# A change to a kernel

A Trainium2 kernel in Tile. Each change is traced through the code before it is run; then its result is given, and at the end why.

## The inputs

From the reference program:

~~~python
D_MODEL = 1024
BATCH = 1
SEQ = 512
DEPTH = 2
SSM_WIDTH = D_MODEL
MLSTM_WIDTH = D_MODEL
MIX_WIDTH = SSM_WIDTH + MLSTM_WIDTH
SSM_GROUP = 16
SSM_GROUPS = SSM_WIDTH // SSM_GROUP
SSM_STATE = 64
MLSTM_HEADS = 4
MLSTM_HEAD_DIM = MLSTM_WIDTH // MLSTM_HEADS
CONV_WIDTH = 4
MLSTM_CHUNK = 64
IN_COLS = 2 * SSM_WIDTH + 3 * MLSTM_WIDTH
EPS = 1e-6
kernel_name = "hybrid_s5_mlstm_parallel_heads"
_first_inputs = setup_inputs
_narrow_inputs = setup_inputs
~~~

The reference program's inputs, by name, type and shape:

~~~text
x: float32 [1, 512, 1024]
c: float32 [1, 1024]
norm_gain: float32 [2, 1024]
w_mod: float32 [2, 1024, 3072]
b_mod: float32 [2, 3072]
w_in: float32 [2, 1024, 5120]
ssm_lambda_re: float32 [2, 64, 64]
ssm_lambda_im: float32 [2, 64, 64]
ssm_log_dt: float32 [2, 64]
ssm_b_re: float32 [2, 64, 64, 16]
ssm_b_im: float32 [2, 64, 64, 16]
ssm_c_re: float32 [2, 64, 16, 64]
ssm_c_im: float32 [2, 64, 16, 64]
ssm_d: float32 [2, 1024]
ssm_w_glu: float32 [2, 1024, 1024]
ssm_b_glu: float32 [2, 1024]
ssm_out_gain: float32 [2, 1024]
m_conv_w: float32 [2, 4, 1024]
m_conv_b: float32 [2, 1024]
m_wq: float32 [2, 4, 256, 256]
m_wk: float32 [2, 4, 256, 256]
m_wv: float32 [2, 4, 256, 256]
m_w_gates: float32 [2, 3072, 8]
m_b_igate: float32 [2, 4]
m_b_fgate: float32 [2, 4]
m_norm_gain: float32 [2, 1024]
m_skip: float32 [2, 1024]
w_out: float32 [2, 2048, 1024]
final_gain: float32 [1024]
~~~

## The kernel

This version passes the check below. Parts that the changes do not touch are left out, as marked.

~~~python
import math
from contextlib import ExitStack
import concourse.bass as bass
import concourse.tile as tile
from concourse import mybir
from concourse._compat import with_exitstack
from concourse.masks import make_identity
F32 = mybir.dt.float32
F32R = mybir.dt.float32r
I32 = mybir.dt.int32
AF = mybir.ActivationFunctionType
ALU = mybir.AluOpType
PSUM = bass.MemoryType.PSUM
DRAM = bass.MemoryType.DRAM
P = 128
D = 1024
T = 512
KT = D // P
NL = 2
H = 4
DH = 256
G = 64
NS = 64
CG = 16
LCH = 8
NCH = T // LCH
EPS = 1e-6
_VEC = [("norm_gain", 8), ("b_mod", 24), ("b_glu", 8), ("out_gain", 8), ("conv_w", 32),
        ("conv_b", 8), ("m_gain", 8), ("skip", 8), ("final_gain", 8)]
VO = {}
_o = 0
for _n, _w in _VEC:
    VO[_n] = _o
    _o += _w
NV = _o
NM = 23
NW = 3
NY = 4
NSS = 11
@with_exitstack
def hybrid_trunk(ctx: ExitStack, tc: tile.TileContext, xT, c_col, vecs, w_mod, w_in, w_glu, w_out,
                 wqkv, wqkvT, wg, gb, s5p, s5b, s5c, s5d, outT, dbg=None):
    nc = tc.nc
    V, S, PE, GP, SY = nc.vector, nc.scalar, nc.tensor, nc.gpsimd, nc.sync
    const = ctx.enter_context(tc.tile_pool(name="const", bufs=1))
    mp = ctx.enter_context(tc.tile_pool(name="mp", bufs=NM))
    wp = ctx.enter_context(tc.tile_pool(name="wp", bufs=NW))
    yp = ctx.enter_context(tc.tile_pool(name="yp", bufs=NY))
    sp = ctx.enter_context(tc.tile_pool(name="sp", bufs=NSS))
    big = ctx.enter_context(tc.tile_pool(name="big", bufs=1))
    small = ctx.enter_context(tc.tile_pool(name="small", bufs=2))
    pp = ctx.enter_context(tc.tile_pool(name="pp", bufs=3, space=PSUM))
    pq = ctx.enter_context(tc.tile_pool(name="pq", bufs=4, space=PSUM))
    pg = ctx.enter_context(tc.tile_pool(name="pg", bufs=1, space=PSUM))
    dr = ctx.enter_context(tc.tile_pool(name="dr", bufs=1, space=DRAM))
    ctx.enter_context(tc.manual_schedule(engines={mybir.EngineType.SP, mybir.EngineType.PE}))
    ld = nc.sync.dma_start
    sto = nc.scalar.dma_start
    def mt(shape, dt=F32, name="m"):
        return mp.tile(shape, dt, tag="m", name=name)
    def wraw(shape, name):
        return wp.tile(shape, F32, tag="wr", name=name)
    def whl(shape, name):
        return (wp.tile(shape, F32R, tag="wh", name="wh_" + name),
                wp.tile(shape, F32R, tag="wl", name="wl_" + name))
    def sw_(shape, name):
        return sp.tile(shape, F32, tag="sw", bufs=3, name=name)
    def st_(shape, dt=F32, name="s"):
        return sp.tile(shape, dt, tag="s", name=name)
    def ptile(shape, name="q"):
        return pq.tile(shape, F32, tag="q", name=name)
    def r32(ap):
        return ap.bitcast(F32)
    def split(hi, lo, src, eng=None):
        S.activation(out=hi, in_=src, func=AF.Copy)
        (eng or V).tensor_tensor(out=lo, in0=src, in1=r32(hi), op=ALU.subtract)
    def rsqrt(out, x, shape):
        y = out
        V.tensor_scalar(out=y.bitcast(I32), in0=x.bitcast(I32), scalar1=-0.5,
                        scalar2=1597463007.0, op0=ALU.mult, op1=ALU.add)
        t = small.tile(shape, F32, tag="rs_t", name="rs_t")
        for _ in range(3):
            V.tensor_tensor(out=t, in0=y, in1=y, op=ALU.mult)
            V.scalar_tensor_tensor(out=t, in0=t, scalar=-0.5, in1=x, op0=ALU.mult, op1=ALU.mult)
            V.scalar_tensor_tensor(out=y, in0=t, scalar=1.5, in1=y, op0=ALU.add, op1=ALU.mult)
    ident = const.tile([P, P], F32, name="ident")
    make_identity(nc, ident)
    zeros = const.tile([P, T], F32, name="zeros")
    V.memset(zeros, 0.0)
    ones = const.tile([P, 2], F32, name="ones")
    V.memset(ones, 1.0)
    inv_d = const.tile([P, 1], F32, name="inv_d")
    V.memset(inv_d, 1.0 / D)
    sgn = const.tile([P, 1], F32, name="sgn")
    V.memset(sgn[0:64], -1.0)
    V.memset(sgn[64:128], 1.0)
    maskneg = const.tile([P, P], F32, name="maskneg")
    V.memset(maskneg, 0.0)
    GP.affine_select(out=maskneg, in_=maskneg, pattern=[[1, P]], base=0, channel_multiplier=-1,
                     compare_op=ALU.is_ge, fill=-1e30)
    onehot = const.tile([H, H, P], F32, name="onehot")
    V.tensor_copy(out=onehot, in_=ident[0:H, 0:H].unsqueeze(2).to_broadcast([H, H, P]))
    vec = const.tile([P, NL, NV], F32, name="vec")
    ld(out=vec, in_=vecs.rearrange("l p v -> p l v"))
    ccol = const.tile([P, KT], F32, name="ccol")
    ld(out=ccol, in_=c_col)
    gbt = const.tile([H, NL, 2], F32, name="gbt")
    ld(out=gbt, in_=gb.rearrange("l h t -> h l t"))
    spar = const.tile([P, NL, 3, G], F32, name="spar")
    ld(out=spar, in_=s5p.rearrange("l p t g -> p l t g"))
    def vcol(l, name, i):
        o = VO[name] + i
        return vec[:, l, o:o + 1]
    sc_t = const.tile([P, KT], F32, name="sc_t")
    S.activation(out=sc_t, in_=ccol, func=AF.Tanh, scale=0.5)
    silc = const.tile([P, KT], F32, name="silc")
    V.scalar_tensor_tensor(out=silc, in0=sc_t, scalar=1.0, in1=ccol, op0=ALU.add, op1=ALU.mult)
    V.tensor_scalar(out=silc, in0=silc, scalar1=0.5, scalar2=None, op0=ALU.mult)
    hb_glu = const.tile([P, NL, KT], F32, name="hb_glu")
    hskip = const.tile([P, NL, KT], F32, name="hskip")
    hgain = const.tile([P, NL, KT], F32, name="hgain")
    for dst, nm in ((hb_glu, "b_glu"), (hskip, "skip"), (hgain, "out_gain")):
        V.tensor_scalar(out=dst, in0=vec[:, :, VO[nm]:VO[nm] + KT], scalar1=0.5, scalar2=None,
                        op0=ALU.mult)
    Cp = [dr.tile([P, G, P], F32, name=f"Cp{l}") for l in range(NL)]
    K2 = [dr.tile([CG, G, 2 * LCH - 1, CG], F32, name=f"K2{l}") for l in range(NL)]
    Ud = [dr.tile([LCH, D, NCH], F32, name=f"Ud{l}") for l in range(NL)]
    Yd = [dr.tile([LCH, D, NCH], F32, name=f"Yd{l}") for l in range(NL)]
    Gd = [dr.tile([2, D, T], F32, name=f"Gd{l}") for l in range(NL)]
    X1 = dr.tile([D, T], F32, name="X1")
    a8r = const.tile([P, NL, 2, 32], F32, name="a8r")
    a8i = const.tile([P, NL, 2, 32], F32, name="a8i")
    def s5_params(l):
        cnt = [0]
        tmp = [mt([P, 16, G], name="part0"), st_([P, 8, G], name="part1")]
        def w_():
            cnt[0] += 1
            i = cnt[0] - 1
            return tmp[i // 16][:, i % 16]
        pw_ = mt([P, 2, G, 8], name="pw")
        tw = mt([P, 2, G, 8], name="tw")
        t0 = small.tile([P, 2, G], F32, tag="t0", name="t0")
        lre, lim, ldt = spar[:, l, 0], spar[:, l, 1], spar[:, l, 2]
        dt, mag, ph, n, sn, cs, ar, ai = (w_() for _ in range(8))
        S.activation(out=dt, in_=ldt, func=AF.Exp)
        V.tensor_tensor(out=mag, in0=lre, in1=dt, op=ALU.mult)
        S.activation(out=mag, in_=mag, func=AF.Exp)
        V.tensor_tensor(out=ph, in0=lim, in1=dt, op=ALU.mult)
        magic = 1.5 * 2.0 ** 23
        V.tensor_scalar(out=n, in0=ph, scalar1=1.0 / (2 * math.pi), scalar2=magic,
                        op0=ALU.mult, op1=ALU.add)
        V.tensor_scalar(out=n, in0=n, scalar1=magic, scalar2=None, op0=ALU.subtract)
# ... lines 153 to 157 left out
        V.tensor_scalar(out=ph, in0=ph, scalar1=0.5, scalar2=None, op0=ALU.mult)
        S.activation(out=cs, in_=ph, func=AF.Abs)
        V.tensor_scalar(out=cs, in0=cs, scalar1=-1.0, scalar2=math.pi / 2, op0=ALU.mult, op1=ALU.add)
        S.activation(out=sn, in_=ph, func=AF.Sin)
        S.activation(out=cs, in_=cs, func=AF.Sin)
        V.tensor_tensor(out=ai, in0=sn, in1=cs, op=ALU.mult)
        V.scalar_tensor_tensor(out=ai, in0=ai, scalar=2.0, in1=mag, op0=ALU.mult, op1=ALU.mult)
        V.tensor_tensor(out=sn, in0=sn, in1=sn, op=ALU.mult)
        V.tensor_scalar(out=sn, in0=sn, scalar1=-2.0, scalar2=1.0, op0=ALU.mult, op1=ALU.add)
        V.tensor_tensor(out=ar, in0=sn, in1=mag, op=ALU.mult)
# ... lines 168 to 170 left out
        V.tensor_copy(out=pr[:, :, 1], in_=ar)
        V.tensor_copy(out=pi[:, :, 1], in_=ai)
        u = st_([P, G, 8], name="pu")
        def cmul(orr, oi, xr, xi, yr, yi, uu):
            V.tensor_tensor(out=orr, in0=xr, in1=yr, op=ALU.mult)
            V.tensor_tensor(out=uu, in0=xi, in1=yi, op=ALU.mult)
            V.tensor_tensor(out=orr, in0=orr, in1=uu, op=ALU.subtract)
            V.tensor_tensor(out=oi, in0=xr, in1=yi, op=ALU.mult)
            V.tensor_tensor(out=uu, in0=xi, in1=yr, op=ALU.mult)
            V.tensor_tensor(out=oi, in0=oi, in1=uu, op=ALU.add)
# ... lines 181 to 196 left out
        V.tensor_tensor(out=den, in0=lre, in1=lre, op=ALU.mult)
        V.tensor_tensor(out=t, in0=lim, in1=lim, op=ALU.mult)
        V.tensor_tensor(out=den, in0=den, in1=t, op=ALU.add)
        V.reciprocal(out=den, in_=den)
        V.tensor_scalar(out=am, in0=ar, scalar1=-1.0, scalar2=None, op0=ALU.add)
        V.tensor_tensor(out=cr, in0=am, in1=lre, op=ALU.mult)
        V.tensor_tensor(out=t, in0=ai, in1=lim, op=ALU.mult)
        V.tensor_tensor(out=cr, in0=cr, in1=t, op=ALU.add)
        V.tensor_tensor(out=cr, in0=cr, in1=den, op=ALU.mult)
        V.tensor_tensor(out=ci, in0=ai, in1=lre, op=ALU.mult)
        V.tensor_tensor(out=t, in0=am, in1=lim, op=ALU.mult)
        V.tensor_tensor(out=ci, in0=ci, in1=t, op=ALU.subtract)
        V.tensor_tensor(out=ci, in0=ci, in1=den, op=ALU.mult)
        wr, wi = st_([P, G, 8], name="wr"), st_([P, G, 8], name="wi")
        def arrange(o1, o2, xr, xi):
            V.tensor_copy(out=o1[0:64], in_=xr[0:64])
            V.tensor_scalar(out=o1[64:128], in0=xi[64:128], scalar1=-1.0, scalar2=None, op0=ALU.mult)
            V.tensor_scalar(out=o2[0:64], in0=xi[0:64], scalar1=-1.0, scalar2=None, op0=ALU.mult)
            V.tensor_scalar(out=o2[64:128], in0=xr[64:128], scalar1=-1.0, scalar2=None, op0=ALU.mult)
# ... lines 216 to 218 left out
        shp = [P, G, 8]
        cmul(wr, wi, pr, pi, c1r.unsqueeze(2).to_broadcast(shp), c1i.unsqueeze(2).to_broadcast(shp), u)
        arrange(tw[:, 0], tw[:, 1], wr, wi)
        V.tensor_scalar(out=pi, in0=pi, scalar1=sgn, scalar2=None, op0=ALU.mult)
        return pw_, t0, tw
    def zero_k2(l):
        z = zeros[0:CG, 0:(LCH - 1) * CG]
        sto(out=K2[l][:, :, 0:LCH - 1, :].rearrange("c g k d -> c g (k d)"),
                     in_=z.unsqueeze(1).to_broadcast([CG, G, (LCH - 1) * CG]))
    GB = 8
    def s5_in_prep(l, pw_, t0, bws):
        kt = mt([P, G, CG], name="kt")
        for b in range(G // GB):
            gs = slice(b * GB, b * GB + GB)
            bt_in = st_([P, 2, GB, CG], name="bt_in")
            ld(out=bt_in, in_=s5b[l, :, :, gs, :])
            ct_in = st_([P, 2, GB, CG], name="ct_in")
            ld(out=ct_in, in_=s5c[l, :, :, gs, :])
            shp = [P, GB, LCH, CG]
            bt = mt(shp, name="bt")
            bu = mt(shp, name="bu")
            V.tensor_tensor(out=bt, in0=pw_[:, 0, gs, :].unsqueeze(3).to_broadcast(shp),
                            in1=bt_in[:, 0].unsqueeze(2).to_broadcast(shp), op=ALU.mult)
            V.tensor_tensor(out=bu, in0=pw_[:, 1, gs, :].unsqueeze(3).to_broadcast(shp),
                            in1=bt_in[:, 1].unsqueeze(2).to_broadcast(shp), op=ALU.mult)
            V.tensor_tensor(out=bt, in0=bt, in1=bu, op=ALU.add)
            c0 = small.tile([P, GB, CG], F32, tag="c0", name="c0")
            c0u = small.tile([P, GB, CG], F32, tag="c0u", name="c0u")
            shc = [P, GB, CG]
            V.tensor_tensor(out=c0, in0=t0[:, 0, gs].unsqueeze(2).to_broadcast(shc), in1=ct_in[:, 0], op=ALU.mult)
            V.tensor_tensor(out=c0u, in0=t0[:, 1, gs].unsqueeze(2).to_broadcast(shc), in1=ct_in[:, 1], op=ALU.mult)
            V.tensor_tensor(out=c0, in0=c0, in1=c0u, op=ALU.add)
            kps = ptile([P, GB, CG], "kps")
            for g in range(GB):
                PE.matmul(kps[:, g, :], lhsT=bt[:, g].rearrange("p k c -> p (k c)"),
                          rhs=c0[:, g, :], start=True, stop=True)
            S.activation(out=kt[:, gs, :], in_=kps, func=AF.Copy)
            bp = mt([P, GB, P], name="bp")
            for hf in range(2):
                tp = ptile([P, 4, P], "tp")
                for g in range(4):
                    PE.transpose(tp[:, g, :], bt[:, 4 * hf + g].rearrange("p k c -> p (k c)"), ident)
                S.activation(out=bp[:, 4 * hf:4 * hf + 4, :], in_=tp, func=AF.Copy)
            bws.append(bp)
            if b == G // GB - 1:
                dd = small.tile([CG, G], F32, tag="dd", name="dd")
                ld(out=dd, in_=s5d[l])
                ddg = mt([CG, G, CG], name="ddg")
                V.tensor_tensor(out=ddg, in0=dd.unsqueeze(2).to_broadcast([CG, G, CG]),
                                in1=ident[0:CG, 0:CG].unsqueeze(1).to_broadcast([CG, G, CG]), op=ALU.mult)
                V.tensor_tensor(out=kt[0:CG], in0=kt[0:CG], in1=ddg, op=ALU.add)
                for tau in range(LCH):
                    sto(out=K2[l][:, :, LCH - 1 + tau, :], in_=kt[tau * CG:(tau + 1) * CG])
            yield
    def s5_out_prep(l, tw):
        for b in range(G // GB):
            gs = slice(b * GB, b * GB + GB)
            ct_in = st_([P, 2, GB, CG], name="ct_in2")
            ld(out=ct_in, in_=s5c[l, :, :, gs, :])
            shp = [P, GB, LCH, CG]
            cw = yp.tile(shp, F32, tag="y", name="cp")
            cu = yp.tile(shp, F32, tag="y", name="cu")
            GP.tensor_tensor(out=cw, in0=tw[:, 0, gs, :].unsqueeze(3).to_broadcast(shp),
                             in1=ct_in[:, 0].unsqueeze(2).to_broadcast(shp), op=ALU.mult)
            GP.tensor_tensor(out=cu, in0=tw[:, 1, gs, :].unsqueeze(3).to_broadcast(shp),
                             in1=ct_in[:, 1].unsqueeze(2).to_broadcast(shp), op=ALU.mult)
            GP.tensor_tensor(out=cw, in0=cw, in1=cu, op=ALU.add)
            sto(out=Cp[l][:, gs, :], in_=cw.rearrange("p g k c -> p g (k c)"))
            yield
    def s5_out_w(l, b):
        gs = slice(b * GB, b * GB + GB)
        cw = mt([P, GB, P], name="cw")
        ld(out=cw, in_=Cp[l][:, gs, :])
        dw = mt([P, GB, P], name="dw")
        for u in range(LCH):
            ld(out=dw[u * CG:(u + 1) * CG],
               in_=K2[l][:, gs, u:u + LCH, :].rearrange("c g k d -> c g (k d)"))
        return cw, dw
    modc = const.tile([P, NL, 24], F32, name="modc")
    def mod_part(l, part):
        acc = mt([P, D], name="macc")
        for k in range(KT):
            wt = wraw([P, D], "wmod")
            ld(out=wt, in_=w_mod[l, k * P:(k + 1) * P, part * D:(part + 1) * D])
            if k == 0:
                V.tensor_scalar(out=acc, in0=wt, scalar1=silc[:, 0:1], scalar2=None, op0=ALU.mult)
            else:
                V.scalar_tensor_tensor(out=acc, in0=wt, scalar=silc[:, k:k + 1], in1=acc,
                                       op0=ALU.mult, op1=ALU.add)
            if k == KT - 1:
                ps = ptile([P, KT], "mps")
                for m in range(KT):
                    PE.matmul(ps[:, m:m + 1], lhsT=acc[:, m * P:(m + 1) * P], rhs=ones[:, 0:1],
                              start=True, stop=True)
                o = VO["b_mod"] + part * KT
                V.tensor_tensor(out=modc[:, l, part * KT:(part + 1) * KT], in0=ps, in1=vec[:, l, o:o + KT],
                                op=ALU.add)
                if part == 1:
                    g = VO["norm_gain"]
                    V.scalar_tensor_tensor(out=modc[:, l, 8:16], in0=modc[:, l, 8:16], scalar=1.0,
                                           in1=vec[:, l, g:g + 8], op0=ALU.add, op1=ALU.mult)
            yield
    def rstd_rows(acc, eps, mul=1.0):
        ss = ptile([P, 4], "ss")
        for j in range(4):
            PE.matmul(ss[:, j:j + 1], lhsT=acc[:, j * P:(j + 1) * P], rhs=inv_d, start=True, stop=True)
        xs = small.tile([P, 4], F32, tag="ss_x", name="ss_x")
        V.tensor_scalar(out=xs, in0=ss, scalar1=eps, scalar2=None, op0=ALU.add)
        rs = small.tile([P, 4], F32, tag="ss_r", name="ss_r")
        rsqrt(rs, xs, [P, 4])
        row = ptile([P, T], "row")
        for j in range(4):
            PE.matmul(row[:, j * P:(j + 1) * P], lhsT=rs[:, j:j + 1].to_broadcast([P, P]), rhs=ident,
                      start=True, stop=True)
        return row
    def sumsq(acc, x, first):
        if first:
            S.activation(out=acc, in_=x, func=AF.Square)
        else:
            q = st_([P, T], name="sq")
            S.activation(out=q, in_=x, func=AF.Square)
            GP.tensor_tensor(out=acc, in0=acc, in1=q, op=ALU.add)
    def load_w(src, name):
        raw = wraw([P, KT, P], name="wr_" + name)
        ld(out=raw, in_=src.rearrange("(k p) n -> p k n", p=P))
        hi, lo = whl([P, KT, P], name)
        split(hi, lo, raw, GP)
        return hi, lo
    def mm3(ps, w, a, first, last):
        PE.matmul(ps, lhsT=w[0], rhs=a[0], start=first, stop=False)
        PE.matmul(ps, lhsT=w[0], rhs=a[1], start=False, stop=False)
        PE.matmul(ps, lhsT=w[1], rhs=a[0], start=False, stop=last)
    def proj(ps, w, acts, first=True, last=True):
        for k in range(KT):
            mm3(ps, (w[0][:, k, :], w[1][:, k, :]), acts[k], first and k == 0, last and k == KT - 1)
    def pair_tiles(dt, name):
        return [mt([P, 2, T], dt, name=f"{name}{i}") for i in range(4)]
    def acts_of(hi, lo):
        return [(hi[k // 2][:, k % 2, :], lo[k // 2][:, k % 2, :]) for k in range(KT)]
    def step(gen, n=1):
        if gen is not None:
            for _ in range(n):
                next(gen, None)
    def chain(*gens):
        for g in gens:
            yield from g
    x_t = big.tile([P, KT, T], F32, tag="big", name="x")
    ld(out=x_t, in_=xT.rearrange("(k p) n -> p k n", p=P))
    step(chain(mod_part(0, 1), mod_part(0, 0)), 99)
    mods = chain(mod_part(0, 2), mod_part(1, 1), mod_part(1, 0), mod_part(1, 2))
    acc0 = st_([P, T], name="acc_x")
    for k in range(KT):
        sumsq(acc0, x_t[:, k, :], k == 0)
    xrow = rstd_rows(acc0, EPS)
    for l in range(NL):
        zero_k2(l)
    par = [None] * NL
    bws = [[] for _ in range(NL)]
    preps = [None] * NL
    outps = [None] * NL
    def start_prep(l):
        par[l] = s5_params(l)
        preps[l] = s5_in_prep(l, par[l][0], par[l][1], bws[l])
        outps[l] = s5_out_prep(l, par[l][2])
    for l in range(NL):
        hh = pair_tiles(F32R, "hh")
        hl = pair_tiles(F32R, "hl")
        for i in range(4):
            for j in range(2):
                k = 2 * i + j
                V.tensor_tensor(out=x_t[:, k], in0=x_t[:, k], in1=xrow, op=ALU.mult)
                V.tensor_scalar(out=x_t[:, k], in0=x_t[:, k], scalar1=modc[:, l, 8 + k:9 + k],
                                scalar2=modc[:, l, k:k + 1], op0=ALU.mult, op1=ALU.add)
                split(hh[i][:, j], hl[i][:, j], x_t[:, k], GP if k % 2 else V)
        hact = acts_of(hh, hl)
        if l == 0:
            start_prep(0)
        def ssm_in_unit(m):
            w = load_w(w_in[l, :, m * P:(m + 1) * P], "si")
            ps = pp.tile([P, T], F32, tag="p", name="ps_si")
            proj(ps, w, hact)
            ut = st_([P, LCH, NCH], name="ut")
            S.activation(out=ut, in_=ps.rearrange("p (n s) -> p s n", s=LCH), func=AF.Copy)
            sto(out=Ud[l][:, m * P:(m + 1) * P, :].rearrange("s c n -> c s n"), in_=ut)
        xms = [None] * H
        xc = [mt([P, 2, T], F32, name=f"xc{h}") for h in range(H)]
        vf = [None] * H
        def min_unit(m):
            h, j = divmod(m, 2)
            if j == 0:
                xms[h] = mt([P, 2, T], name="xm")
            w = load_w(w_in[l, :, 2 * D + m * P:2 * D + (m + 1) * P], "mi")
            ps = pp.tile([P, T], F32, tag="p", name="ps_mi")
            proj(ps, w, hact)
            xm = xms[h]
            S.activation(out=xm[:, j], in_=ps, func=AF.Copy)
            cv = st_([P, T], name="cv")
            V.tensor_scalar(out=cv, in0=xm[:, j], scalar1=vcol(l, "conv_w", 3 * 8 + m),
                            scalar2=vcol(l, "conv_b", m), op0=ALU.mult, op1=ALU.add)
            for tap in range(3):
                sh = 3 - tap
                V.scalar_tensor_tensor(out=cv[:, sh:], in0=xm[:, j, 0:T - sh],
                                       scalar=vcol(l, "conv_w", tap * 8 + m), in1=cv[:, sh:],
                                       op0=ALU.mult, op1=ALU.add)
            th = st_([P, T], name="cth")
            S.activation(out=th, in_=cv, func=AF.Tanh, scale=0.5)
            V.scalar_tensor_tensor(out=xc[h][:, j], in0=th, scalar=1.0, in1=cv, op0=ALU.add, op1=ALU.mult)
        gm = pg.tile([P, 16, 8], F32, tag="g", name="gm")
        gw = {}
        def fold_unit(h):
            if h == 0:
                gw["t"] = mt([P, 24, 8], name="wgt")
                ld(out=gw["t"], in_=wg[l])
                V.tensor_scalar(out=gw["t"][:, 8:16], in0=gw["t"][:, 8:16], scalar1=1.0 / 16, scalar2=None,
                                op0=ALU.mult)
            wgt = gw["t"]
            wT = []
            for t3 in range(3):
                t_ = sw_([P, 2, DH], "wT")
                ld(out=t_, in_=wqkvT[l, t3, h].rearrange("(e p) d -> p e d", p=P))
                wT.append(t_)
            for dtl in range(2):
                ds_ = slice(dtl * P, (dtl + 1) * P)
                for n in range(4):
                    ti, e = divmod(n, 2)
                    PE.matmul(gm[:, 2 * h + dtl, :], lhsT=wT[ti][:, e, ds_],
                              rhs=wgt[:, ti * 8 + 2 * h + e, :], start=n == 0, stop=n == 3)
                for e in range(2):
                    PE.matmul(gm[:, 8 + 2 * h + dtl, :], lhsT=wT[2][:, e, ds_],
                              rhs=wgt[:, 16 + 2 * h + e, :], start=e == 0, stop=e == 1)
            if h == H - 1:
                gmf = small.tile([P, 16, 8], F32, tag="gmf", name="gmf")
                V.tensor_scalar(out=gmf[:, 0:8], in0=gm[:, 0:8], scalar1=0.5, scalar2=None, op0=ALU.mult)
                V.tensor_copy(out=gmf[:, 8:16], in_=gm[:, 8:16])
                gl = [mt([P, 8, P], F32R, name=f"gl{i}") for i in range(2)]
                gw["gl"] = gl
                for i in range(2):
                    for j in range(2):
                        V.tensor_copy(out=gl[i][:, 4 * j:4 * j + 4], in_=zeros.rearrange("p (a b) -> p a b", a=4))
                    src = gmf[:, 8 * i:8 * i + 8]
                    for j in range(2):
                        V.tensor_copy(out=gl[i][:, :, 32 * j:32 * j + 4], in_=src[:, :, 4 * j:4 * j + 4])
                        V.tensor_tensor(out=gl[i][:, :, 64 + 32 * j:68 + 32 * j], in0=src[:, :, 4 * j:4 * j + 4],
                                        in1=r32(gl[i][:, :, 32 * j:32 * j + 4]), op=ALU.subtract)
                gw["ps"] = pg.tile([P, T], F32, tag="g", name="gps")
        def gate_mm(h, s_, hi, lo):
            for j in range(2):
                for t_, ap in enumerate((hi, lo)):
                    PE.matmul(gw["ps"], lhsT=gw["gl"][1 - s_][:, 2 * h + j, :], rhs=ap[:, j, :],
                              start=(h == 0 and s_ == 0 and j == 0 and t_ == 0),
                              stop=(h == 3 and s_ == 1 and j == 1 and t_ == 1))
# ... lines 470 to 496 left out
        def ub_load():
            for b in range(4):
                u = yp.tile([P, 16, NCH], F32, tag="y", name="ub")
                for tau in range(LCH):
                    ld(out=u[tau * CG:(tau + 1) * CG],
                       in_=Ud[l][LCH - 1 - tau, b * 256:(b + 1) * 256, :].rearrange("(g c) n -> c g n", c=CG))
                ub.append(u)
        def v5_unit(b):
            if b == 0:
                s5["st"] = big.tile([P, NCH, 2, 32], F32, tag="big", name="st")
                V.memset(s5["st"][:, 0], 0.0)
            st = s5["st"]
            vps = ptile([P, GB, NCH], "vps")
            for g in range(GB):
                gg = b * GB + g
                PE.matmul(vps[:, g, :], lhsT=bws[l][b][:, g, :], rhs=ub[gg // 16][:, gg % 16, :],
                          start=True, stop=True)
            g2, p0 = divmod(b * GB, 32)
            for r in range(2):
                S.activation(out=st[64 * g2:64 * g2 + 64, 1:NCH, r, p0:p0 + GB],
                             in_=vps[64 * r:64 * r + 64, :, 0:NCH - 1].rearrange("p g n -> p n g"),
                             func=AF.Copy)
        def scan_gen():
            st = s5["st"]
            for n in range(1, NCH):
                ta = small.tile([P, 2, 32], F32, tag="sc_a", name="sc_a")
                tb = small.tile([P, 2, 32], F32, tag="sc_b", name="sc_b")
                V.tensor_tensor(out=ta, in0=a8r[:, l], in1=st[:, n - 1], op=ALU.mult)
                V.tensor_tensor(out=tb, in0=a8i[:, l], in1=st[:, n - 1, ::-1, :], op=ALU.mult)
                V.tensor_tensor(out=ta, in0=ta, in1=st[:, n], op=ALU.add)
                V.tensor_tensor(out=st[:, n], in0=ta, in1=tb, op=ALU.add)
                yield
        yts = {}
        def y5_unit(b8):
# ... lines 531 to 546 left out
            for g in range(GB):
                PE.matmul(yps[:, g, :], lhsT=dw[:, g, :], rhs=ub[b][:, hf * GB + g, :],
                          start=True, stop=False)
                PE.matmul(yps[:, g, :], lhsT=cw[:, g, :], rhs=sc[:, g, :], start=False, stop=True)
            q = st_([P, GB, NCH], name="gq")
            S.activation(out=q, in_=yps, func=AF.Square)
            V.scalar_tensor_tensor(out=q, in0=q, scalar=1.0 / 0.044715, in1=yps, op0=ALU.add, op1=ALU.mult)
            S.activation(out=q, in_=q, func=AF.Tanh, scale=math.sqrt(2 / math.pi) * 0.044715)
            V.scalar_tensor_tensor(out=yt[:, hf * GB:(hf + 1) * GB, :], in0=q, scalar=1.0, in1=yps,
                                   op0=ALU.add, op1=ALU.mult)
            if hf == 1:
                for j in range(LCH):
                    sto(out=Yd[l][j, b * 256:(b + 1) * 256, :].rearrange("(g c) n -> c g n", c=CG),
                        in_=yt[j * CG:(j + 1) * CG])
        def gate_unit(which, m):
            o = (4 * D, D)[which]
            w = load_w(w_in[l, :, o + m * P:o + (m + 1) * P], "ga")
            ps = pp.tile([P, T], F32, tag="p", name="ps_ga")
            proj(ps, w, hact)
            th = st_([P, T], name="gath")
            S.activation(out=th, in_=ps, func=AF.Tanh, scale=0.5)
            V.scalar_tensor_tensor(out=th, in0=th, scalar=1.0, in1=ps, op0=ALU.add, op1=ALU.mult)
            sto(out=Gd[l][which, m * P:(m + 1) * P, :], in_=th)
        sgo = [None] * H
        wos = {}
        def o_unit(u):
            h, t2 = divmod(u, 2)
            if t2 == 0:
                sgo[h] = mt([P, 4, DH], name="sgo")
                wo = []
                for kh2 in range(2):
                    raw = wraw([P, 4, DH], "wr_o")
                    ld(out=raw, in_=w_in[l, kh2 * 512:(kh2 + 1) * 512,
                                         3 * D + h * DH:3 * D + (h + 1) * DH]
                       .rearrange("(k p) n -> p k n", p=P))
                    whi, wlo = whl([P, 4, DH], "o")
                    split(whi, wlo, raw, GP)
                    wo.append((whi, wlo))
                wos[h] = wo
            wo = wos[h]
            ps = pp.tile([P, 2, DH], F32, tag="p", name="ps_o")
            for tt in range(2):
                i = 2 * t2 + tt
                ts = slice(i * P, (i + 1) * P)
                for k in range(KT):
                    a = (hact[k][0][:, ts], hact[k][1][:, ts])
                    b_ = (wo[k // 4][0][:, k % 4, :], wo[k // 4][1][:, k % 4, :])
                    mm3(ps[:, tt, :], a, b_, k == 0, k == KT - 1)
            S.activation(out=sgo[h][:, 2 * t2:2 * t2 + 2, :], in_=ps, func=AF.Tanh, scale=0.5)
        rows = {}
        def gate_rows():
            gps = gw["ps"]
            def row(name):
                return st_([H, T], name="row_" + name)
# ... lines 601 to 615 left out
        def gate_cols():
            cps = ptile([P, 2, 4, H], "cps")
            for q_, src in enumerate((rows["gi"], rows["mm"])):
                for j in range(4):
                    PE.transpose(cps[:, q_, j, :], src[:, j * P:(j + 1) * P], ident[0:H, 0:H])
            rcol = small.tile([P, 4, H], F32, tag="rcol", name="rcol")
            V.tensor_copy(out=rcol, in_=cps[:, 0])
            ecol = small.tile([P, 4, H], F32, tag="ecol", name="ecol")
            S.activation(out=ecol, in_=cps[:, 1], func=AF.Exp, scale=-1.0)
            rows.update(rcol=rcol, ecol=ecol)
        hd = [dict() for _ in range(H)]
        def qk_unit(h):
            xch = yp.tile([P, 2, T], F32R, tag="y", name="xch2")
            xcl = yp.tile([P, 2, T], F32R, tag="y", name="xcl2")
# ... lines 630 to 653 left out
        def s_unit(h):
# ... lines 655 to 658 left out
            pa_h = wp.tile([P, 1024], F32R, tag="wh", name="pa_h")
            pa_l = wp.tile([P, 1024], F32R, tag="wl", name="pa_l")
# ... lines 661 to 688 left out
        def pv_unit(h):
# ... lines 690 to 692 left out
            mv = small.tile([P, 4, 2], F32, tag="mv", name="mv")
            rc = small.tile([P, 4], F32, tag="rc", name="rc")
            for j in range(4):
# ... lines 696 to 703 left out
                bs = small.tile([P, 6], F32, tag="bs", name="bs")
# ... lines 705 to 708 left out
            var = small.tile([P, 4], F32, tag="var", name="var")
# ... lines 710 to 712 left out
            rs = small.tile([P, 4], F32, tag="ln_r", name="ln_r")
# ... lines 714 to 740 left out
        def y_load():
            for i in range(4):
                y2[i] = yp.tile([P, 2, LCH, NCH], F32, tag="y", name="y2")
                yh[i] = mt([P, 2, T], F32R, name="yh")
                yl[i] = mt([P, 2, T], F32R, name="yl")
                for e in range(2):
                    ld(out=y2[i][:, e], in_=Yd[l][:, (2 * i + e) * P:(2 * i + e + 1) * P, :].rearrange("j c n -> c j n"))
                for e in range(2):
                    split(yh[i][:, e].rearrange("p (n j) -> p n j", j=LCH),
                          yl[i][:, e].rearrange("p (n j) -> p n j", j=LCH),
                          y2[i][:, e].rearrange("p j n -> p n j"))
            gy["act"] = acts_of(yh, yl)
            gy["acc"] = st_([P, T], name="acc_y")
        def glu_unit(m):
            w = load_w(w_glu[l, :, m * P:(m + 1) * P], "gl")
            ps = pp.tile([P, T], F32, tag="p", name="ps_gl")
            proj(ps, w, gy["act"])
            th = st_([P, T], name="gth")
            S.activation(out=th, in_=ps, func=AF.Tanh, scale=0.25, bias=hb_glu[:, l, m:m + 1])
            yv = y2[m // 2][:, m % 2].rearrange("p j n -> p n j")
            V.scalar_tensor_tensor(out=yv, in0=th.rearrange("p (n j) -> p n j", j=LCH), scalar=1.0, in1=yv,
                                   op0=ALU.add, op1=ALU.mult)
            accy = gy["acc"]
            if m == 0:
                S.activation(out=accy.rearrange("p (n j) -> p n j", j=LCH), in_=yv, func=AF.Square)
            else:
                q = st_([P, T], name="sq")
                S.activation(out=q.rearrange("p (n j) -> p n j", j=LCH), in_=yv, func=AF.Square)
                GP.tensor_tensor(out=accy, in0=accy, in1=q, op=ALU.add)
        sh_ = [None] * 4
        sl_ = [None] * 4
        def s_gate(yrow):
            for i in range(4):
                sh_[i] = mt([P, 2, T], F32R, name="sh")
                sl_[i] = mt([P, 2, T], F32R, name="sl")
                for e in range(2):
                    m = 2 * i + e
                    gt = st_([P, T], name="gt_s")
                    ld(out=gt, in_=Gd[l][1, m * P:(m + 1) * P, :])
                    yv = y2[i][:, e].rearrange("p j n -> p n j")
                    V.scalar_tensor_tensor(out=gt.rearrange("p (n j) -> p n j", j=LCH),
                                           in0=gt.rearrange("p (n j) -> p n j", j=LCH),
                                           scalar=hgain[:, l, m:m + 1], in1=yv, op0=ALU.mult, op1=ALU.mult)
                    V.tensor_tensor(out=gt, in0=gt, in1=yrow, op=ALU.mult)
                    split(sh_[i][:, e], sl_[i][:, e], gt, GP if e else V)
        for m in range(KT):
            ssm_in_unit(m)
            if l == 0 or m < 4:
                step(preps[l], 1)
            if l == 0:
                step(outps[0], 1)
        min_unit(0)
        ub_load()
        min_unit(1)
        for m in range(2, 6):
            min_unit(m)
            v5_unit(2 * (m - 2))
            v5_unit(2 * (m - 2) + 1)
            fold_unit(m - 2)
        min_unit(6)
# ... lines 801 to 803 left out
        scan = scan_gen()
        step(scan, 8)
        gate_unit(1, 0)
        step(scan, 8)
        v_unit(2)
        step(scan, 8)
# ... lines 810 to 853 left out
        nx = big.tile([P, KT, T], F32, tag="big", name="nx")
        accx = st_([P, T], name="acc_x")
        xsrc = xT if l == 0 else X1
        mact = acts_of(mh, ml)
        ops_ = {}
        def out_m(m):
            ops_[m] = pp.tile([P, T], F32, tag="p", name="ps_out")
            wm = load_w(w_out[l, D:2 * D, m * P:(m + 1) * P], "om")
            proj(ops_[m], wm, mact, True, False)
        def out_s(m):
            ws = load_w(w_out[l, 0:D, m * P:(m + 1) * P], "os")
            ps = ops_.pop(m)
            proj(ps, ws, acts_of(sh_, sl_), False, True)
            xo = st_([P, T], name="xo")
            ld(out=xo, in_=xsrc[m * P:(m + 1) * P, :])
            V.scalar_tensor_tensor(out=nx[:, m], in0=ps, scalar=modc[:, l, 16 + m:17 + m], in1=xo,
                                   op0=ALU.mult, op1=ALU.add)
            if l + 1 < NL:
                sto(out=X1[m * P:(m + 1) * P, :], in_=nx[:, m])
            sumsq(accx, nx[:, m], m == 0)
        out_m(0)
        yrow_ps = rstd_rows(gy["acc"], 16 * EPS)
        yrow = st_([P, T], name="yrow")
        S.activation(out=yrow, in_=yrow_ps, func=AF.Copy)
        s_gate(yrow)
        out_m(1)
        out_m(2)
        for m in range(KT):
            out_s(m)
            if m + 3 < KT:
                out_m(m + 3)
            if l + 1 < NL:
                if m == 0:
                    start_prep(l + 1)
                elif m >= 4:
                    step(preps[l + 1])
                step(outps[l + 1])
        xrow = rstd_rows(accx, EPS)
        x_t = nx
    for k in range(KT):
        o = VO["final_gain"] + k
        V.scalar_tensor_tensor(out=x_t[:, k], in0=x_t[:, k], scalar=vec[:, 0, o:o + 1], in1=xrow,
                               op0=ALU.mult, op1=ALU.mult)
        sto(out=outT[k * P:(k + 1) * P], in_=x_t[:, k])
def _layout(inputs):
    import numpy as np
    f = {k: np.asarray(v) for k, v in inputs.items()}
    def cols(a):
        return np.swapaxes(a.reshape(a.shape[0], -1, P), 1, 2)
    def dup(a):
        t = np.swapaxes(a, 1, 2)
        return np.concatenate([t, t], axis=1)
    cw = f["m_conv_w"].reshape(NL, -1)
# ... lines 907 to 915 left out
    s5c = np.stack([np.concatenate([cr, cr], 1), np.concatenate([ci, ci], 1)], axis=2)
# ... lines 917 to 934 left out
_INS = ["xT", "c_col", "vecs", "w_mod", "w_in", "w_glu", "w_out", "wqkv", "wqkvT", "wg", "gb",
        "s5p", "s5b", "s5c", "s5d"]
def kernel(**inputs):
# ... lines 938 to 944 left out
    for name in _INS:
        a = np.ascontiguousarray(laid[name])
        arrays[f"in_{name}_dram"] = a
        args.append(nc.dram_tensor(f"in_{name}_dram", a.shape, mybir.dt.from_np(a.dtype),
                                   kind="ExternalInput").ap())
    args.append(nc.dram_tensor("out_0_dram", (D, T), F32, kind="ExternalOutput").ap())
# ... lines 951 to 955 left out
~~~

## The check

Each version is built for the chip and then run in the instruction-level simulator with its race detector on. The run must end, and the outputs must be finite and agree with the reference within bounds. A version can fail by a data race, a semaphore race, a deadlock, NaN or inf, wrong values, a read of memory that it has not written, or a refusal by the build. The simulator fills memory that was never written with NaN and refuses most reads of bytes that still belong to an earlier tile. Tile gives a tile its slot at its first write; tiles of one tag take their slots in the order in which the code first writes them, while other ready work may be reordered; a deadlock over slots is found when the kernel is built.

## Change 1, to the kernel above

~~~diff
--- before.py
+++ after.py
@@ -37,6 +37,8 @@
 NW = 3
 NY = 4
 NSS = 11
+NSTART = 6
+LA = 2
 @with_exitstack
 def hybrid_trunk(ctx: ExitStack, tc: tile.TileContext, xT, c_col, vecs, w_mod, w_in, w_glu, w_out,
                  wqkv, wqkvT, wg, gb, s5p, s5b, s5c, s5d, outT, dbg=None):
@@ -130,6 +132,7 @@
     X1 = dr.tile([D, T], F32, name="X1")
     a8r = const.tile([P, NL, 2, 32], F32, name="a8r")
     a8i = const.tile([P, NL, 2, 32], F32, name="a8i")
+    hh = hl = None
     def s5_params(l):
         cnt = [0]
         tmp = [mt([P, 16, G], name="part0"), st_([P, 8, G], name="part1")]
@@ -338,12 +341,49 @@
             q = st_([P, T], name="sq")
             S.activation(out=q, in_=x, func=AF.Square)
             GP.tensor_tensor(out=acc, in0=acc, in1=q, op=ALU.add)
-    def load_w(src, name):
-        raw = wraw([P, KT, P], name="wr_" + name)
-        ld(out=raw, in_=src.rearrange("(k p) n -> p k n", p=P))
-        hi, lo = whl([P, KT, P], name)
-        split(hi, lo, raw, GP)
-        return hi, lo
+    def w_src(l, key):
+        kind, m = key[0], key[1]
+        c = slice(m * P, (m + 1) * P)
+        if kind == "in":
+            return w_in[l, :, c].rearrange("(k p) n -> p k n", p=P)
+        if kind == "gl":
+            return w_glu[l, :, c].rearrange("(k p) n -> p k n", p=P)
+        if kind == "om":
+            return w_out[l, D:2 * D, c].rearrange("(k p) n -> p k n", p=P)
+        if kind == "os":
+            return w_out[l, 0:D, c].rearrange("(k p) n -> p k n", p=P)
+        h, kh = divmod(m, 2)
+        return w_in[l, kh * 512:(kh + 1) * 512, 3 * D + h * DH:3 * D + (h + 1) * DH] \
+            .rearrange("(k p) n -> p k n", p=P)
+    plan = []
+    for l in range(NL):
+        ks = [("in", m) for m in range(NSTART if l == 0 else 0, KT)]
+        ks += [("in", 2 * KT + m) for m in range(KT)]
+        ks += [("in", KT + m) for m in range(KT)] + [("in", 4 * KT + m) for m in range(KT)]
+        ks += [("o", u) for u in range(8)]
+        ks += [("gl", m) for m in range(KT)]
+        ks += [("om", 0), ("om", 1), ("om", 2), ("os", 0)]
+        for m in range(1, KT):
+            ks += [("os", m)] + ([("om", m + 2)] if m + 2 < KT else [])
+        plan += [(l, k) for k in ks]
+    wq = {"used": 0, "made": 0}
+    ready = {}
+    def prefetch():
+        while wq["made"] < len(plan) and wq["made"] - wq["used"] < LA:
+            l, key = plan[wq["made"]]
+            wq["made"] += 1
+            shape = [P, 4, DH] if key[0] == "o" else [P, KT, P]
+            raw = wraw(shape, name="wr_" + key[0])
+            ld(out=raw, in_=w_src(l, key))
+            hi, lo = whl(shape, key[0])
+            split(hi, lo, raw, GP)
+            ready[(l, key)] = (hi, lo)
+    def weight(l, *key):
+        assert plan[wq["used"]] == (l, key), (plan[wq["used"]], l, key)
+        prefetch()
+        wq["used"] += 1
+        prefetch()
+        return ready.pop((l, key))
     def mm3(ps, w, a, first, last):
         PE.matmul(ps, lhsT=w[0], rhs=a[0], start=first, stop=False)
         PE.matmul(ps, lhsT=w[0], rhs=a[1], start=False, stop=False)
@@ -363,15 +403,13 @@
         for g in gens:
             yield from g
     x_t = big.tile([P, KT, T], F32, tag="big", name="x")
-    ld(out=x_t, in_=xT.rearrange("(k p) n -> p k n", p=P))
-    step(chain(mod_part(0, 1), mod_part(0, 0)), 99)
+    for k in range(KT):
+        ld(out=x_t[:, k], in_=xT[k * P:(k + 1) * P])
     mods = chain(mod_part(0, 2), mod_part(1, 1), mod_part(1, 0), mod_part(1, 2))
     acc0 = st_([P, T], name="acc_x")
     for k in range(KT):
         sumsq(acc0, x_t[:, k, :], k == 0)
     xrow = rstd_rows(acc0, EPS)
-    for l in range(NL):
-        zero_k2(l)
     par = [None] * NL
     bws = [[] for _ in range(NL)]
     preps = [None] * NL
@@ -380,26 +418,73 @@
         par[l] = s5_params(l)
         preps[l] = s5_in_prep(l, par[l][0], par[l][1], bws[l])
         outps[l] = s5_out_prep(l, par[l][2])
+    def scale_x():
+        for k in range(KT):
+            V.tensor_tensor(out=x_t[:, k], in0=x_t[:, k], in1=xrow, op=ALU.mult)
+    def h_tile(l, k):
+        S.activation(out=x_t[:, k], in_=x_t[:, k], func=AF.Identity, scale=modc[:, l, 8 + k:9 + k],
+                     bias=modc[:, l, k:k + 1])
+        split(hh[k // 2][:, k % 2], hl[k // 2][:, k % 2], x_t[:, k], GP if k % 2 else V)
+    def u_store(l, m, ps):
+        ut = st_([P, LCH, NCH], name="ut")
+        S.activation(out=ut, in_=ps.rearrange("p (n s) -> p s n", s=LCH), func=AF.Copy)
+        sto(out=Ud[l][:, m * P:(m + 1) * P, :].rearrange("s c n -> c s n"), in_=ut)
+    hh = pair_tiles(F32R, "hh")
+    hl = pair_tiles(F32R, "hl")
+    scale_x()
+    ps0 = [pp.tile([P, T], F32, tag="p", name="ps_si") if m < 3 else ptile([P, T], "ps_si2")
+           for m in range(NSTART)]
+    for k in range(KT):
+        acc = st_([P, 2, P], name="macc0")
+        for k4 in range(2):
+            wt = mt([P, 4, 2, P], name="wmod0")
+            for part in range(2):
+                ld(out=wt[:, :, part],
+                   in_=w_mod[0, k4 * 512:(k4 + 1) * 512, part * D + k * P:part * D + (k + 1) * P]
+                   .rearrange("(k p) n -> p k n", p=P))
+            for j in range(4):
+                sc = silc[:, 4 * k4 + j:4 * k4 + j + 1]
+                if k4 == 0 and j == 0:
+                    V.tensor_scalar(out=acc, in0=wt[:, j], scalar1=sc, scalar2=None, op0=ALU.mult)
+                else:
+                    V.scalar_tensor_tensor(out=acc, in0=wt[:, j], scalar=sc, in1=acc, op0=ALU.mult, op1=ALU.add)
+        raw = wraw([P, NSTART * P], "wr_0")
+        ld(out=raw, in_=w_in[0, k * P:(k + 1) * P, 0:NSTART * P])
+        whi, wlo = whl([P, NSTART * P], "0")
+        split(whi, wlo, raw, GP)
+        mps = pg.tile([P, 2], F32, tag="g", name="mps0")
+        for part in range(2):
+            PE.matmul(mps[:, part:part + 1], lhsT=acc[:, part], rhs=ones[:, 0:1], start=True, stop=True)
+        o, g = VO["b_mod"], VO["norm_gain"] + k
+        V.tensor_tensor(out=modc[:, 0, k:k + 1], in0=mps[:, 0:1], in1=vec[:, 0, o + k:o + k + 1], op=ALU.add)
+        V.scalar_tensor_tensor(out=modc[:, 0, 8 + k:9 + k], in0=mps[:, 1:2], scalar=1.0,
+                               in1=vec[:, 0, o + 8 + k:o + 9 + k], op0=ALU.add, op1=ALU.add)
+        V.tensor_tensor(out=modc[:, 0, 8 + k:9 + k], in0=modc[:, 0, 8 + k:9 + k], in1=vec[:, 0, g:g + 1],
+                        op=ALU.mult)
+        h_tile(0, k)
+        a = (hh[k // 2][:, k % 2], hl[k // 2][:, k % 2])
+        for m in range(NSTART):
+            ms = slice(m * P, (m + 1) * P)
+            mm3(ps0[m], (whi[:, ms], wlo[:, ms]), a, k == 0, k == KT - 1)
+    for m in range(NSTART):
+        u_store(0, m, ps0[m])
     for l in range(NL):
-        hh = pair_tiles(F32R, "hh")
-        hl = pair_tiles(F32R, "hl")
-        for i in range(4):
-            for j in range(2):
-                k = 2 * i + j
-                V.tensor_tensor(out=x_t[:, k], in0=x_t[:, k], in1=xrow, op=ALU.mult)
-                V.tensor_scalar(out=x_t[:, k], in0=x_t[:, k], scalar1=modc[:, l, 8 + k:9 + k],
-                                scalar2=modc[:, l, k:k + 1], op0=ALU.mult, op1=ALU.add)
-                split(hh[i][:, j], hl[i][:, j], x_t[:, k], GP if k % 2 else V)
+        if l > 0:
+            hh = pair_tiles(F32R, "hh")
+            hl = pair_tiles(F32R, "hl")
+            scale_x()
+            for k in range(KT):
+                h_tile(l, k)
         hact = acts_of(hh, hl)
         if l == 0:
             start_prep(0)
+            for l2 in range(NL):
+                zero_k2(l2)
         def ssm_in_unit(m):
-            w = load_w(w_in[l, :, m * P:(m + 1) * P], "si")
+            w = weight(l, "in", m)
             ps = pp.tile([P, T], F32, tag="p", name="ps_si")
             proj(ps, w, hact)
-            ut = st_([P, LCH, NCH], name="ut")
-            S.activation(out=ut, in_=ps.rearrange("p (n s) -> p s n", s=LCH), func=AF.Copy)
-            sto(out=Ud[l][:, m * P:(m + 1) * P, :].rearrange("s c n -> c s n"), in_=ut)
+            u_store(l, m, ps)
         xms = [None] * H
         xc = [mt([P, 2, T], F32, name=f"xc{h}") for h in range(H)]
         vf = [None] * H
@@ -407,7 +492,7 @@
             h, j = divmod(m, 2)
             if j == 0:
                 xms[h] = mt([P, 2, T], name="xm")
-            w = load_w(w_in[l, :, 2 * D + m * P:2 * D + (m + 1) * P], "mi")
+            w = weight(l, "in", 2 * KT + m)
             ps = pp.tile([P, T], F32, tag="p", name="ps_mi")
             proj(ps, w, hact)
             xm = xms[h]
@@ -559,8 +644,7 @@
                     sto(out=Yd[l][j, b * 256:(b + 1) * 256, :].rearrange("(g c) n -> c g n", c=CG),
                         in_=yt[j * CG:(j + 1) * CG])
         def gate_unit(which, m):
-            o = (4 * D, D)[which]
-            w = load_w(w_in[l, :, o + m * P:o + (m + 1) * P], "ga")
+            w = weight(l, "in", (4, 1)[which] * KT + m)
             ps = pp.tile([P, T], F32, tag="p", name="ps_ga")
             proj(ps, w, hact)
             th = st_([P, T], name="gath")
@@ -573,16 +657,7 @@
             h, t2 = divmod(u, 2)
             if t2 == 0:
                 sgo[h] = mt([P, 4, DH], name="sgo")
-                wo = []
-                for kh2 in range(2):
-                    raw = wraw([P, 4, DH], "wr_o")
-                    ld(out=raw, in_=w_in[l, kh2 * 512:(kh2 + 1) * 512,
-                                         3 * D + h * DH:3 * D + (h + 1) * DH]
-                       .rearrange("(k p) n -> p k n", p=P))
-                    whi, wlo = whl([P, 4, DH], "o")
-                    split(whi, wlo, raw, GP)
-                    wo.append((whi, wlo))
-                wos[h] = wo
+                wos[h] = [weight(l, "o", 2 * h), weight(l, "o", 2 * h + 1)]
             wo = wos[h]
             ps = pp.tile([P, 2, DH], F32, tag="p", name="ps_o")
             for tt in range(2):
@@ -752,7 +827,7 @@
             gy["act"] = acts_of(yh, yl)
             gy["acc"] = st_([P, T], name="acc_y")
         def glu_unit(m):
-            w = load_w(w_glu[l, :, m * P:(m + 1) * P], "gl")
+            w = weight(l, "gl", m)
             ps = pp.tile([P, T], F32, tag="p", name="ps_gl")
             proj(ps, w, gy["act"])
             th = st_([P, T], name="gth")
@@ -783,17 +858,17 @@
                                            scalar=hgain[:, l, m:m + 1], in1=yv, op0=ALU.mult, op1=ALU.mult)
                     V.tensor_tensor(out=gt, in0=gt, in1=yrow, op=ALU.mult)
                     split(sh_[i][:, e], sl_[i][:, e], gt, GP if e else V)
-        for m in range(KT):
+        for m in range(NSTART if l == 0 else 0, KT):
             ssm_in_unit(m)
-            if l == 0 or m < 4:
-                step(preps[l], 1)
-            if l == 0:
-                step(outps[0], 1)
+            step(preps[l], 2 if l == 0 else 1)
+            step(outps[l], 1)
         min_unit(0)
         ub_load()
         min_unit(1)
         for m in range(2, 6):
             min_unit(m)
+            step(preps[l], 1)
+            step(outps[l], 1)
             v5_unit(2 * (m - 2))
             v5_unit(2 * (m - 2) + 1)
             fold_unit(m - 2)
@@ -858,10 +933,10 @@
         ops_ = {}
         def out_m(m):
             ops_[m] = pp.tile([P, T], F32, tag="p", name="ps_out")
-            wm = load_w(w_out[l, D:2 * D, m * P:(m + 1) * P], "om")
+            wm = weight(l, "om", m)
             proj(ops_[m], wm, mact, True, False)
         def out_s(m):
-            ws = load_w(w_out[l, 0:D, m * P:(m + 1) * P], "os")
+            ws = weight(l, "os", m)
             ps = ops_.pop(m)
             proj(ps, ws, acts_of(sh_, sl_), False, True)
             xo = st_([P, T], name="xo")
@@ -878,14 +953,16 @@
         s_gate(yrow)
         out_m(1)
         out_m(2)
-        for m in range(KT):
-            out_s(m)
-            if m + 3 < KT:
-                out_m(m + 3)
+        out_s(0)
+        for m in range(1, KT + 1):
+            if m < KT:
+                out_s(m)
+                if m + 2 < KT:
+                    out_m(m + 2)
             if l + 1 < NL:
-                if m == 0:
+                if m == 1:
                     start_prep(l + 1)
-                elif m >= 4:
+                elif m >= 5:
                     step(preps[l + 1])
                 step(outps[l + 1])
         xrow = rstd_rows(accx, EPS)
~~~

### Trace

**Step 1. Hunks in order.**
- Constants `NSTART = 6`, `LA = 2`.
- `hh = hl = None` ahead of the closures.
- `load_w` becomes `w_src`, `plan`, `prefetch`, `weight`; tags `wr`, `wh`, `wl`, 3 slots each.
- `x_t` is loaded by 8 DMAs; the `mod_part(0, 1)`/`mod_part(0, 0)` call and the early `zero_k2` go.
- New `scale_x`, `h_tile`, `u_store`, and a start phase with 6 accumulators `ps0` (3 in `p`, 3 in `q`), `mps0` in `g`, `wmod0` in `m`, `macc0` in `s`.
- The layer loop builds `hh`/`hl` only for l > 0; `zero_k2` follows `start_prep(0)`.
- `min_unit`, `gate_unit`, `o_unit`, `glu_unit`, `out_m`, `out_s` call `weight`.
- The ssm loop starts at 6 for l = 0, stepping `preps` by 2 and `outps` by 1; new steps of both go into the m = 2..5 loop, after `ub_load()`.
- The output loop is shifted by one.

**Step 2. Closures.** `h_tile` reads `hh`, `hl`, `x_t`, `modc` from the enclosing function. `hh = pair_tiles(F32R, "hh")` runs before the first `h_tile(0, 0)`, and `x_t = nx` precedes the l = 1 use. Names are bound.

**Step 3. PSUM in the start phase.** Do the banks suffice? `ps0` takes the 3 `p` slots and 3 of the 4 `q` slots; the fourth `q` slot holds `xrow`, last read in `scale_x`. `mps0` takes `g`. That is 8 banks. Each `ps0[m]` accumulates alone in its bank, k = 0 starting and k = 7 stopping. In `mps0` the second `start=True` clears only bits, as the Trainium skill's PSUM page states, and column 0 is already complete, so its data stays.

**Step 4. Modulation values.** For k = 0, part 1: `in0=mps[:, 1:2], scalar=1.0, in1=vec[:, 0, o + 8 + k:...]`, add and add, then times `norm_gain`: (ps + 1 + b)·gain, the old expression. Rows `k4 * 512` + j·128 pair with `silc` column 4·k4 + j; k4 = 1, j = 3 gives column 7. The only PSUM input of each vector instruction is in0. `h_tile` has scale and bias as [P, 1] pointers on ScalarE, which the skill allows. The values agree.

**Step 5. Weight order and slots.** With LA = 2, after `weight` the current tile and two prefetched ones fill 3 slots. In `o_unit` with t2 = 0, o0 and o1 are live while o2 and o3 have been requested; o3 needs o0's slot, released by the matmuls of `o_unit(1)`. PE does not wait for o3 there, provided nothing of tag `wh` that PE needs earlier comes between. `pa_h` in `s_unit` shares that tag; where `s_unit` stands relative to `o_unit` is in left-out lines 810 to 853. This stays open and is not used.

**Step 6. Preps for layer 0.** m = 6, 7 step twice each: 4. m = 2, 3, 4, 5 add one each before `v5_unit`: counts 5, 6, 7, 8. `v5_unit(0)`, `(1)` need `bws` 0, 1; `v5_unit(6)`, `(7)` come after count 8. Tag `m` at m = 4: `hh`/`hl` 8, `xm`/`xc` 6, `pw`/`tw`/`kt` 3, `bws` 4 and 5, `wgt` 1, `bt`, `bu`, `bp` 3: 23 of 23. It fits by that count.

**Step 7. Out preps for layer 0: how many steps?** `s5_out_prep` yields once per b, G // GB = 8. The printed calls give m = 6, 7: 2; m = 2..5: 4. Total 6. The output loop steps only `outps[l + 1]`. Groups 48:64 of `Cp[0]` would then have no printed writer. The earlier code finished all 8 in the ssm loop; left-out lines could add steps only if they already held harmless ones. This is a strong suspicion of reading unwritten DRAM.

**Step 8. Where do the out preps get their slots?** `cw = yp.tile(shp, F32, tag="y", name="cp")` and `cu = yp.tile(shp, F32, tag="y", name="cu")` use tag `y`, `NY = 4`. `ub_load()` makes `for b in range(4): u = yp.tile(..., tag="y", name="ub")`, so all 4 slots. First writes of tag `y` in code order for l = 0:
- m = 6: cp0, cu0. m = 7: cp1, cu1.
- `ub_load`: ub0, ub1, ub2, ub3, once the two pairs are released after their `sto`.
- m = 2: cp2, cu2. m = 3: cp3, cu3. And so on.

Formerly all cp and cu came before `ub_load`, so the order was harmless. Now cp2 needs a slot while four `ub` tiles are alive.

**Step 9. When is a `ub` tile released?** `v5_unit` reads it through `rhs=ub[gg // 16]`, but so does `y5_unit`: `rhs=ub[b][:, hf * GB + g, :]`. With the printed `hf` and the store to `Yd[l][j, b * 256:...]`, each b serves two units of 8 groups, so ub0 is held through y5 groups 0 and 1, ub1 through groups 2 and 3. Release therefore comes after the y5 matmuls, not after v5.

**Step 10. Can cp2/cu2 be placed by then?** `y5_unit` multiplies by `cw[:, g, :]`, and `s5_out_w` loads that with `ld(out=cw, in_=Cp[l][:, gs, :])`. Groups 0 and 1 of `Cp[0]` were stored by the first two steps. After y5 units 0 and 1, at best one slot (ub0's) is free. cp2 takes it. cu2 needs a second slot: ub1, ub2 or ub3.
- ub1 is released after y5 unit 2, which reads `Cp[0]` groups 16:24.
- These are stored by `sto(out=Cp[l][:, gs, :], in_=cw...)` after `GP.tensor_tensor(out=cw, in0=cw, in1=cu, op=ALU.add)`.
- That add needs cu2 written.
- ub2 and ub3 wait on still later units 4 to 7: the `Cp` parts of 4 and 5 come from later steps, and the loads of 6 and 7 stay behind unit 2's on SP, which `manual_schedule` keeps in written order.

So cu2 waits for ub1, ub1 waits for y5 unit 2, unit 2 waits for `Cp` part 2, and that waits for cu2. The cycle closes. For ub1 and ub2 another y5 order does not escape it: releasing either requires a `Cp` part from 2 to 5, and part 2 is the first to be written; ub3 stays held as long as units 6 and 7 are written after unit 2.

**Step 11. Could reordering on GpSimd break the cycle?** The waits are over slots and data, not queue position, and tiles of one tag are first written in code order. Any later `y` tile (`xch2`, `y2`) also queues behind cu2. Had the loads from `Cp` ignored part 2's store, the value would be unwritten, but Tile tracks read after write on that DRAM tile. Nothing printed releases ub1 early.

**Step 12. Remaining places.** The output loop keeps counts: `start_prep(1)` at m = 1, `preps[1]` at m = 5..8 (4, the rest in layer 1's ssm loop), `outps[1]` at m = 1..8 (8, all before layer 1's `ub_load`). `zero_k2` writes only the margin 0:7 of `K2` and still precedes the y5 loads. Layer 1 is sound in these respects.

**Step 13. Weighing.** Two faults stand: the slot cycle on tag `y`, certain on every schedule and met while slots are handed out during the build; and the two missing steps of `outps[0]`, which would only show in a run. The first precedes the second. The forecast is a deadlock over the `y` slots, reported at build time.

Verdict before the run: it deadlocks (chance of passing: 3 in 100).

### Result

The version deadlocked.

~~~text
DeadlockException: Deadlock detected!
Tile cu_1170 (needed by I-1172, InstTensorTensor from kernel.py::286) is waiting for a slot of tag 'y' of pool 'yp' (bufs=4); all of that tag's slots are held by cp_1169, ub_1022, ub_1031, ub_1040.
If the tiles on a line above must be live at the same time, raise bufs= for their tag or give some of them another tag.
  line 1028, in kernel: with _tile.TileContext(nc) as tc:
~~~

## Trying a fix

Steps 8 to 10 found it: cu_1170 is cu2, cp_1169 is cp2 in ub0's old slot, and ub_1022, ub_1031, ub_1040 are ub1 to ub3. All eight parts must precede `ub_load()`; four steps at m = 6 and 7 also supply step 7's missing two.

~~~diff
--- before.py
+++ after.py
@@ -862,5 +862,5 @@
             ssm_in_unit(m)
             step(preps[l], 2 if l == 0 else 1)
-            step(outps[l], 1)
+            step(outps[l], 4)
         min_unit(0)
         ub_load()
@@ -869,5 +869,4 @@
             min_unit(m)
             step(preps[l], 1)
-            step(outps[l], 1)
             v5_unit(2 * (m - 2))
             v5_unit(2 * (m - 2) + 1)
~~~

Two times four steps write all of `Cp[0]` before any `ub`; each pair needs only its own store to free its slots, and `tw` leaves tag `m` sooner. For l = 1 `outps` is already exhausted. The risk is the fault that this one may hide: prefetched weights fill tags `wh` and `wl`, which `pa_h` and `pa_l` share, and the order of `s_unit` and `o_unit` is not printed. That keeps the chance moderate. Chance of passing: 62 in 100.

The patched version passed the check.

The run confirms that the slot cycle is gone and that the feared `wh` clash does not occur; the patched version was not run on a chip. The patch cures the fault for the check, giving up the spread of `outps[0]` over m = 2..5. "All eight parts must precede `ub_load()`" is too strong: another tag for `cw`/`cu` could also serve. The second hunk drops what are then no-ops, untested alone.

## Why change 1 failed

Tiles of one tag get their slots in the order of their first writes. A step that needs two slots of tag `y` may therefore follow `ub_load()` only if two `ub` tiles can be released without what that step or a later one stores. Before change 1, the ssm loop ran all eight steps of `outps[0]` ahead of `ub_load()`, and that order protected these lines.

A second rule concerns the count: the calls have to store all eight parts of `Cp[0]`, each before that part is read. The printed calls of change 1 gave six of eight; the patched version gives eight.

On a chip. The build stops while the instructions are being ordered, so no program exists and nothing reaches a chip.

The trace in hindsight. Steps 8 to 10 decided it. Step 10's order of y5 units leans on the partly left-out `y5_unit` and its unseen calls; the message gives the holders, not that chain.



The failing version never reached a run, and the patched version also makes the two calls that step 7 missed among the printed ones, so no run showed the missing parts by themselves.

To carry over. When generator steps that take slots of a shared tag are moved past a point that leaves fewer of that tag's slots free than a step needs, check whether the holders' last readers depend on what those steps store, and count that every part is still stored before it is read.
